# A change to a kernel

A Trainium2 kernel in raw Bass. Each change is traced through the code before it is run; then its result is given, and at the end why.

## The inputs

From the reference program:

~~~python
D_MODEL = 1024
BATCH = 1
SEQ = 256
DEPTH = 2
D_FF = 2816
MLA_HEADS = 4
MLA_Q_LORA = 384
MLA_KV_LORA = 256
MLA_NOPE = 128
MLA_ROPE = 64
MLA_V = 128
MLA_W = MLA_HEADS * MLA_V
MLSTM_HEADS = 4
MLSTM_DH = 128
MLSTM_W = MLSTM_HEADS * MLSTM_DH
MLSTM_CONV = 4
RET_HEADS = 4
RET_DH = 128
RET_W = RET_HEADS * RET_DH
N_BRANCH = 3
Q_BLOCK = 128
CHUNK = 128
ROPE_THETA = 10000.0
NORM_EPS = 1e-5
NEG_INF = -1e30
DN_ALPHA = (2 * DEPTH) ** 0.25
DN_BETA = (8 * DEPTH) ** -0.25
IN_SPLITS = (MLA_Q_LORA, MLA_KV_LORA, MLA_ROPE,
             MLSTM_W, MLSTM_W, MLSTM_W,
             MLSTM_HEADS, MLSTM_HEADS, MLSTM_W,
             RET_W, RET_W, RET_W, RET_W,
             N_BRANCH * D_MODEL)
IN_COLS = sum(IN_SPLITS)
kernel_name = 'hybrid_mla_mlstm_retention_macaron_deepnorm'
~~~

The reference program's inputs, by name, type and shape:

~~~text
x: float32 [1, 256, 1024]
positions: int32 [1, 256]
ffn1_w_gate: float32 [2, 1024, 2816]
ffn1_w_up: float32 [2, 1024, 2816]
ffn1_w_down: float32 [2, 2816, 1024]
ln1_g: float32 [2, 1024]
ln1_b: float32 [2, 1024]
w_in: float32 [2, 1024, 7880]
mla_q_norm_g: float32 [2, 384]
mla_w_uq: float32 [2, 384, 768]
mla_kv_norm_g: float32 [2, 256]
mla_w_ukv: float32 [2, 256, 1024]
mlstm_conv_w: float32 [2, 4, 1024]
mlstm_conv_b: float32 [2, 1024]
mlstm_gate_b: float32 [2, 8]
mlstm_norm_g: float32 [2, 512]
ret_norm_g: float32 [2, 512]
w_br_mla: float32 [2, 512, 1024]
w_br_mlstm: float32 [2, 512, 1024]
w_br_ret: float32 [2, 512, 1024]
gate_b: float32 [2, 3, 1024]
w_out: float32 [2, 1024, 1024]
ln2_g: float32 [2, 1024]
ln2_b: float32 [2, 1024]
ffn2_w_gate: float32 [2, 1024, 2816]
ffn2_w_up: float32 [2, 1024, 2816]
ffn2_w_down: float32 [2, 2816, 1024]
ln3_g: float32 [2, 1024]
ln3_b: float32 [2, 1024]
~~~

## The kernel

This version passes the check below. Parts that the changes do not touch are left out, as marked.

~~~python
from contextlib import ExitStack
import concourse.bass as bass
import numpy as np
from concourse import mybir
F32 = mybir.dt.float32
F32R = mybir.dt.float32r
I32 = mybir.dt.int32
ALU = mybir.AluOpType
ACT = mybir.ActivationFunctionType
AX = mybir.AxisListType
P = 128
DEPTH, SEQ, D_MODEL, D_FF = 2, 256, 1024, 2816
TT = SEQ // P
KC = D_MODEL // P
HEADS, DH = 4, 128
ROPE = 64
Q_LORA, KV_LORA = 384, 256
QC, VC = Q_LORA // P, KV_LORA // P
# ... lines 19 to 27 left out
UNIT = 2048
# ... lines 29 to 38 left out
LINE, ROW, SHIFT = 64, 512, 16
# ... lines 40 to 60 left out
def constants():
# ... lines 62 to 64 left out
    c[:, at["ident"]:at["ident"] + P] = np.eye(P)
    c[:, at["ones"]:at["ones"] + P] = 1.0
# ... lines 67 to 79 left out
    for n, half in enumerate((DH // 2, ROPE // 2)):
        c[:, at["invf"] + n] = np.float32(THETA) ** (-(i % half).astype(np.float32) / np.float32(half))
        c[:, at["sign"] + n] = np.where(i % (2 * half) < half, -1.0, 1.0)
# ... lines 83 to 86 left out
def build(nc, a):
    ctx = ExitStack()
    at = [nc.sbuf_base]
    def place(name, shape, dt, offset):
        return nc.alloc_sbuf_tensor_at(name, shape, dt, offset=offset)
    def sb(name, shape, dt=F32):
        nbytes = 4 * int(np.prod(shape[1:]))
        t = place(name, shape, dt, region(nbytes, LINE if nbytes >= 512 else 32))
        return t
    def region(nbytes, line=LINE):
        start = at[0] + line - 1 & -line
        at[0] = start + nbytes
        return start
    def sem(name):
        return ctx.enter_context(nc.semaphore(name))
    cst = sb("cst", [P, NCONST])
    par_all = sb("par_all", [P, DEPTH, NPAR])
    tables = sb("tables", [P, 4, SEQ])
    cos_r, sin_r, cos_m, sin_m = (tables[:, n, :] for n in range(4))
    r_raw = region(4 * RING * PITCH)
    raw, wlo = (place(name, [P, RING * PITCH], dt, r_raw) for name, dt in (("raw", F32), ("wlo", F32R)))
    whi = sb("whi", [P, RING * UNIT + 2 * SHIFT], F32R)
# ... lines 109 to 115 stand in the diff
    mv = sb("mv", [P, TT, 2])
    std = sb("std", [P, TT])
    rstd = sb("rstd", [P, TT])
    shift = sb("shift", [P, TT])
    mx = sb("mx", [P, HEADS, 2])
    rowsum = sb("rowsum", [P, HEADS, 2])
    rinv = sb("rinv", [P, HEADS, 2])
    a_col = sb("a_col", [P, 2, TT, HEADS])
    warm = sb("warm", [P, 1])
    assert at[0] <= nc.sbuf_top, (at[0], nc.sbuf_top)
    silu = place("silu", [P, 2 * SEQ], F32, r_u2)
# ... lines 127 to 133 stand in the diff
    usum = place("usum", [P, 2 * SEQ], F32, r_u2 + 14336)
    PADW = SEQ + CONV - 1
    conv_in = place("conv_in", [P, 8, PADW], F32, r_u2)
    rv = place("rv", [P, TT, HEADS * DH], F32, r_u2)
    rg = place("rg", [P, HEADS, TT, DH], F32, r_u2 + 4096)
    rot = place("rot", [P, 2 * SEQ], F32, r_u2 + 8320)
    rot_sw = place("rot_sw", [P, 2 * SEQ], F32, r_u2 + 10368)
    bc = place("bc", [P, HEADS, SEQ], F32, r_u2 + 12416)
    sc = place("sc", [P, 2, 384], F32, r_u2 + 16512)
    pt = place("pt", [P, 2, 384], F32, r_u2 + 19584)
    row_i = place("row_i", [HEADS, SEQ], F32, r_b + 5120)
    row_f = place("row_f", [HEADS, SEQ], F32, r_b + 6144)
# ... lines 146 to 151 left out
    hq = place("hq", [P, 2, 2, TT], F32, r_rows + 576)
    lat = place("lat", [P, QC + VC, SEQ], F32, r_y)
    lat_sq = place("lat_sq", [P, QC + VC, SEQ], F32, r_y + 5120)
    lhi = place("lhi", [P, QC + VC, SEQ], F32R, r_y + 10240)
    llo = place("llo", [P, QC + VC, SEQ], F32R, r_y + 15360)
    yhi = place("yhi", [P, 3, HEADS, SEQ], F32R, r_y)
    ylo = place("ylo", [P, 3, HEADS, SEQ], F32R, r_y + 12288)
# ... lines 159 to 166 stand in the diff
    v_mla = place("v_mla", [P, TT, HEADS * DH], F32, r_b + 11264)
    hn = place("hn", [P, 4, 2 * SEQ], F32, r_b)
    mo = place("mo", [P, HEADS, TT, DH], F32, r_b + 8192)
    lat_rs = place("lat_rs", [P, 2 * SEQ], F32, r_b + 13312)
    ml_qk = place("ml_qk", [P, 8, SEQ], F32, r_qk)
    merged = place("merged", [P, KC, SEQ], F32, r_qk)
    ml_v = place("ml_v", [P, TT, HEADS, DH + 1], F32, r_mv)
    gate = place("gate", [P, 4, SEQ], F32, r_mv)
    rq = place("rq", [P, HEADS, SEQ], F32, r_rq)
    rk = place("rk", [P, HEADS, SEQ], F32, r_rk)
    pos_i = place("pos_i", [P, SEQ], I32, r_y)
    pos_f = place("pos_f", [P, SEQ], F32, r_y + 1024)
    ang = place("ang", [P, SEQ], F32, r_y + 2048)
    turns = place("turns", [P, SEQ], F32, r_y + 3072)
    whole = place("whole", [P, SEQ], F32, r_y + 4096)
    ps = ctx.enter_context(nc.psum_tensor("ps", [P, 8, 512], F32))
# ... lines 183 to 188 left out
    ident, ones = C("ident"), C("ones")
    square_loaded, const_loaded = sem("square_loaded"), sem("const_loaded")
    x_loaded, out_stored = [sem(f"x_loaded{t}") for t in range(TT)], sem("out_stored")
# ... lines 192 to 194 left out
    angle_step, sin_ready, sign_ready = sem("angle_step"), sem("sin_ready"), sem("sign_ready")
    half_loaded = [sem(f"half_loaded{n}") for n in range(2)]
    half_hi, half_lo = sem("half_hi"), sem("half_lo")
    zeros_ready = sem("zeros_ready")
# ... lines 199 to 204 stand in the diff
    rows_lo, rows_up, rows_turned = sem("rows_lo"), sem("rows_up"), sem("rows_turned")
    x_lower, x_upper = sem("x_lower"), sem("x_upper")
    rows_scaled, out_ready = sem("rows_scaled"), sem("out_ready")
    tok_done, tok_silu, tok_hid = sem("tok_done"), sem("tok_silu"), sem("tok_hid")
    hid_turned = sem("hid_turned")
    x_hi, x_ready = sem("x_hi"), sem("x_ready")
# ... lines 211 to 223 left out
    log_f, g_row_ready, a_row_ready, m_row_ready = sem("log_f"), sem("g_row"), sem("a_row"), sem("m_row")
# ... lines 225 to 231 left out
    y_hi, y_lo = sem("y_hi"), sem("y_lo")
# ... lines 233 to 236 left out
    def load_no(n):
        own = [l * U_LAYER + MIX_BASE + 4 for l in range(DEPTH)]
        double = [l * U_LAYER + base + u for l in range(DEPTH) for base in FFN_BASE for u in range(2)]
# ... lines 240 to 267 left out
    def gate_no(l, w, j):
        return nth_ffn(l, w) * (NF - 1) + j
    def up_no(l, w, j):
# ... lines 271 to 276 stand in the diff
                + [2048] * (MIX_FIXED - 12 + MIX_LOOP + MIX_OUT))
    def size_of(n):
        k = n % U_LAYER - MIX_BASE
# ... lines 280 to 289 left out
    BANK = {n: 4 + i % 4 for i, n in enumerate(PROJ)} | {n: i % 4 for i, n in enumerate(SMALL)}
# ... lines 291 to 293 left out
    GATE_BANK, BRANCH_BANK = (4, 5), (6, 7)
# ... lines 295 to 297 left out
    def _(sp):
        for s, n in ((gates_ready, 1), (branch_added, 1)):
            sp.sem_inc(s, n)
        def load_x(t):
            sp.dma_start(z[:, t, :], a["x"][0, t * P:(t + 1) * P, :]).then_inc(x_loaded[t], 16)
        load_x(0)
        def load(n, src, shape):
            if n >= RING:
                sp.wait_ge(w_used, done_no(freed_by(n)))
            sp.dma_start(unit(raw, n).rearrange("p (a b) -> p a b", a=shape[0]), src)\
# ... lines 308 to 313 stand in the diff
            rows = slice(half * D_MODEL // 2, (half + 1) * D_MODEL // 2)
            load(l * U_LAYER + MIX_BASE + m, chunks(a["w_in"][l, rows, lo:lo + 512]), (KC // 2, 512))
        def ffn(l, w):
# ... lines 317 to 323 left out
            for u in range(2):
                dst = unit(raw, base + u).rearrange("p (k c n) -> p k c n", k=KC // 2, c=2)
                if base + u >= RING:
                    sp.wait_ge(w_used, done_no(freed_by(base + u)))
                if l == w == 0:
                    for part, loaded in ((slice(0, 2), half_loaded[u]), (slice(2, 4), w_loaded[u])):
                        kks = slice(4 * u + part.start, 4 * u + part.stop)
                        for c, src in enumerate(gate_up):
                            sp.dma_start(dst[:, part, c, :], src[:, kks, :]).then_inc(loaded, 16)
                    if u == 0:
                        load_x(1)
                else:
# ... lines 336 to 341 stand in the diff
            load(base + 3 * NF - 1, rows(NF - 1), (2, D_MODEL))
        def mixer(l):
            m0 = l * U_LAYER + MIX_BASE
# ... lines 345 to 349 left out
            sp.wait_ge(w_used, done_no(freed_by(n)))
            dst = unit(raw, n).rearrange("p (a b) -> p a b", a=KC)
            for c0, lo, width in ((0, 512, 192), (192, C_GATES, 32), (C2 - HEADS, C_GATES + HEADS, HEADS)):
                sp.dma_start(dst[:, :, c0:c0 + width], chunks(a["w_in"][l, :, lo:lo + width]))\
# ... lines 354 to 359 left out
            for m, c in ((12, C_RQ), (14, C_RK), (16, C_RV), (18, C_MO), (20, C_RG)):
                for i in range(2):
                    if c in (C_RV, C_MO, C_RG):
                        load_half(l, m + i, c, i)
# ... lines 364 to 369 stand in the diff
                    load(m0 + 24 + 6 * b + 3 * h, chunks(a["w_br"][l, b, :, 512 * h:512 * h + 512]), (HEADS, 512))
            for i in range(MIX_OUT):
                load(m0 + 40 + i, chunks(a["w_out"][l, 256 * i:256 * i + 256, :]), (2, D_MODEL))
        for l in range(DEPTH):
# ... lines 374 to 382 stand in the diff
            sp.dma_start(a["out"][0, t * P:(t + 1) * P, part], z[:, t, part]).then_inc(out_stored, 16)
        sp.wait_ge(out_stored, 2 * TT * 16)
    @block.gpsimd
    def _(pool):
# ... lines 387 to 389 left out
        pool.dma_start(pos_i[:, :], a["positions"][0, :].partition_broadcast(P)).then_inc(const_loaded, 16)
# ... lines 391 to 393 left out
        for n in range(4):
# ... lines 395 to 397 left out
            pool.tensor_scalar(ang[:, :], pos_f[:, :], C("invf", 1, n // 2), None, ALU.mult).then_inc(angle_step, 1)
            pool.wait_ge(angle_step, s0 + 1)
            pool.tensor_scalar(turns[:, :], ang[:, :], 1 / TWO_PI, quarter, ALU.mult, ALU.add).then_inc(angle_step, 1)
            pool.wait_ge(angle_step, s0 + 2)
            pool.tensor_scalar(turns[:, :], turns[:, :], ROUND, None, ALU.add).then_inc(angle_step, 1)
            pool.wait_ge(angle_step, s0 + 3)
            pool.tensor_scalar(turns[:, :], turns[:, :], ROUND, None, ALU.subtract).then_inc(angle_step, 1)
            for i, part in enumerate((PI_A, PI_B, PI_C)):
                pool.wait_ge(angle_step, s0 + 4 + 2 * i)
                pool.tensor_scalar(whole[:, :], turns[:, :], part, None, ALU.mult).then_inc(angle_step, 1)
# ... lines 408 to 410 left out
            pool.tensor_scalar(ang[:, :], ang[:, :], quarter * TWO_PI, None, ALU.add).then_inc(angle_step, 1)
# ... lines 412 to 414 left out
        for n in (1, 3):
            pool.tensor_scalar(tables[:, n, :], tables[:, n, :], C("sign", 1, n // 2), None,
                               ALU.mult).then_inc(sign_ready, 1)
    @block.scalar
    def _(act):
        def hi(n):
# ... lines 421 to 424 left out
            act.activation(unit(whi, n), unit(raw, n), ACT.Copy).then_inc(w_hi, 1)
        def ffn(l, w):
            base = l * U_LAYER + FFN_BASE[w]
            nth = nth_ffn(l, w)
            def tile_silu(t):
                if t == 0:
                    act.wait_ge(tok_done, nth + 1)
# ... lines 432 to 434 left out
            def gate_of(j):
# ... lines 436 to 438 left out
                act.activation(halves(gsum[:, :]), ps[:, FFN_GATE:FFN_GATE + 2, SEQ:], ACT.Copy).then_inc(gate_part, 1)
            def silu_of(j):
# ... lines 441 to 443 left out
                else:
                    act.wait_ge(tok_hid, tile_no(nth, 1))
                act.activation(silu[:, :], gsum[:, :], ACT.Silu).then_inc(silu_done, 1)
            def up_of(j):
                act.wait_ge(w_used, done_no(base + 3 * j))
                act.activation(halves(usum[:, :]), ps[:, FFN_UP:FFN_UP + 2, SEQ:], ACT.Copy).then_inc(up_part, 1)
# ... lines 450 to 465 left out
        def scale_x(stage, t):
            act.wait_ge(rows_turned, half_no(stage, t, 1))
            tok = slice(t * P, (t + 1) * P)
# ... lines 469 to 476 left out
            last.then_inc(x_upper, 1)
        def layer_norm(l, w):
            turn = l * 3 + w
            act.activation(warm[:, :], C("eps", 1), ACT.Sqrt)
            for t in range(TT):
                act.wait_ge(ln_var, tile_no(turn, t))
# ... lines 483 to 486 left out
                act.wait_ge(ln_shift, tile_no(turn, t))
# ... lines 488 to 490 left out
        def mixer(l):
# ... lines 492 to 551 left out
            for i in range(4):
                act.wait_ge(w_used, done_no(m0 + 5 + i))
                act.activation(conv_in[:, 2 * i:2 * i + 2, CONV - 1:PADW], halves(ps[:, BANK[f"qk{i}"], :]),
                               ACT.Copy).then_inc(conv_copied, 1)
# ... lines 556 to 614 left out
            for t in range(TT):
# ... lines 616 to 620 left out
            for t in range(TT):
                gates(rg, t, f"rg{t}", ACT.Silu).then_inc(rg_ready, 1)
            head_std(1)
            for b in range(3):
                turn = l * 3 + b
                for h in range(2):
                    for i in range(3):
# ... lines 628 to 631 left out
                        act.wait_ge(branch_added, turn * 4 + (2 + i if h else 1))
                        if b == h == 0:
                            act.wait_ge(ml_summed, l * 4 + 4)
                        for c in range(2):
# ... lines 636 to 641 stand in the diff
            part = half * UNIT // 2, UNIT // 2
            act.wait_ge(w_loaded[n] if half else half_loaded[n], 32)
            act.activation(unit(whi, n, *part), unit(raw, n, *part), ACT.Copy).then_inc(w_hi if half else half_hi, 1)
        act.dma_start(cst[:, 0:2 * P], a["consts"][:, 0:2 * P]).then_inc(square_loaded, 16)
# ... lines 646 to 652 left out
        for l in range(DEPTH):
# ... lines 654 to 662 left out
    def _(dve):
# ... lines 664 to 666 left out
        def ffn(l, w):
            base = l * U_LAYER + FFN_BASE[w]
            nth = nth_ffn(l, w)
            def tile_product(t):
                dve.wait_ge(tok_silu, tile_no(nth, t))
                part = slice(t * SEQ, (t + 1) * SEQ)
                dve.scalar_tensor_tensor(out=hid[:, part], in0=ps[:, TILE_BANK[t], SEQ:], scalar=0.5 / ALPHA,
                                         in1=silu[:, part], op0=ALU.mult, op1=ALU.mult).then_inc(tok_hid, 1)
            def tile_split():
                dve.wait_ge(hid_turned, nth + 1)
# ... lines 677 to 679 left out
            def gate_sum(j):
                dve.wait_ge(gate_part, gate_no(l, w, j))
                dve.tensor_tensor(halves(gsum[:, :]), ps[:, FFN_GATE:FFN_GATE + 2, 0:SEQ], halves(gsum[:, :]), ALU.add)\
                   .then_inc(gate_summed, 1)
            def product(j):
                if j < NF - 1:
                    dve.wait_ge(up_part, up_no(l, w, j))
                    dve.tensor_tensor(halves(usum[:, :]), ps[:, FFN_UP:FFN_UP + 2, 0:SEQ], halves(usum[:, :]), ALU.add)\
# ... lines 688 to 695 left out
                dve.scalar_tensor_tensor(out=hid[:, :], in0=up, scalar=0.5 / ALPHA, in1=silu[:, :],
                                         op0=ALU.mult, op1=ALU.mult).then_inc(prod_done, 1)
# ... lines 698 to 705 left out
                                  ALU.subtract).then_inc(hid_lo, 1)
            if nth:
                lo(base + 2)
            tile_product(0)
# ... lines 710 to 715 stand in the diff
                lo(base + 3 * j + 2)
                gate_sum(j)
                if base + 3 * j + 3 < N_UNITS:
                    lo(base + 3 * j + 3)
                product(j)
# ... lines 721 to 732 stand in the diff
            if stage == 0:
                last = dve.tensor_copy(xf[:, 0:4, tok], ps[:, 4, :].rearrange("p (k n) -> p k n", k=4))
            else:
                l, w = (stage - 1) // 3, (stage - 1) % 3
                for k in range(4):
                    last = dve.tensor_scalar(xf[:, k, tok], ps[:, 4, k * P:(k + 1) * P], par_col(l, "ln_g", 8 * w + k),
                                             par_col(l, "ln_b", 8 * w + k), ALU.mult, ALU.add)
            last.then_inc(x_lower, 1)
            dve.wait_ge(x_lower, tile_no(stage, t))
            split_x(stage, t, 0)
        def layer_norm(l, w):
            turn = l * 3 + w
            last_turn = turn == 3 * DEPTH - 1
            def measure(b):
                if b < 3:
                    dve.wait_ge(y_bank, turn * 3 + (b + 1))
# ... lines 749 to 751 left out
            def aggregate(t):
                dve.wait_ge(ln_stats, turn * 4 + (2 * t + 2))
                dve.bn_aggr(mv[:, t, :], flat(stats[:, t, :, :])).then_inc(ln_var, 1)
            def invert(t):
                dve.wait_ge(ln_std, tile_no(turn, t))
# ... lines 757 to 763 stand in the diff
                        invert(t)
                    part = slice(512 * c, 512 * c + 512)
                    dve.scalar_tensor_tensor(out=z[:, t, part], in0=ps[:, 2 * t + c, :], scalar=mv[:, t, 0:1],
                                             in1=g_row[:, part], op0=ALU.subtract, op1=ALU.mult).then_inc(rows_scaled, 1)
                for c in range(2):
                    part = slice(512 * c, 512 * c + 512)
                    dve.wait_ge(rows_scaled, 2 * t + c + 1)
                    dve.scalar_tensor_tensor(out=z[:, t, part], in0=z[:, t, part], scalar=rstd[:, t:t + 1],
                                             in1=b_row[:, part], op0=ALU.mult, op1=ALU.add).then_inc(out_ready, 1)
            def normalise(t):
                dve.scalar_tensor_tensor(out=shift[:, t:t + 1], in0=mv[:, t, 0:1], scalar=-1.0, in1=rstd[:, t:t + 1],
                                         op0=ALU.mult, op1=ALU.mult).then_inc(ln_shift, 1)
                dve.tensor_scalar(z[:, t, 0:512], ps[:, 2 * t, :], mv[:, t, 0:1], rstd[:, t:t + 1],
                                  ALU.subtract, ALU.mult).then_inc(rows_lo, 1)
# ... lines 778 to 785 left out
                store_rows(1)
                return
            invert(0)
# ... lines 789 to 800 stand in the diff
        def mixer(l):
            m0 = l * U_LAYER + MIX_BASE
            def stt(out, in0, scalar, op0, in1, op1):
                return dve.scalar_tensor_tensor(out=out, in0=in0, scalar=scalar, in1=in1, op0=op0, op1=op1)
            def rotate(r, dst, cos, sin, n=2):
# ... lines 806 to 810 left out
                dve.tensor_tensor(wide(rot), wide(rot), factors[0], ALU.mult)
                dve.tensor_tensor(wide(rot_sw), wide(rot_sw), factors[1], ALU.mult).then_inc(rot_parts, 1)
                dve.wait_ge(rot_parts, l * 6 + (r + 1))
                if dst is None:
                    for i in range(2):
                        r_h = slice(ROPE * i, ROPE * i + ROPE)
                        last = dve.tensor_tensor(q_rope[r_h, i::2, :], wide(rot)[r_h], wide(rot_sw)[r_h], ALU.add)
                    last.then_inc(rotated, 1)
                else:
                    dve.tensor_tensor(dst, wide(rot), wide(rot_sw), ALU.add).then_inc(rotated, 1)
            def conv(i):
                dve.wait_ge(conv_copied, l * 4 + (i + 1))
                dve.wait_ge(conv_pad, l + 1)
                for n, tap in enumerate(range(CONV - 1, -1, -1)):
                    for c, j in enumerate((2 * i, 2 * i + 1)):
                        col = par_col(l, "conv_w", 8 * tap + j)
                        shifted = conv_in[:, j, tap:tap + SEQ]
                        if n == 0:
                            dve.tensor_scalar(ml_qk[:, j, :], shifted, col, par_col(l, "conv_b", j),
                                              ALU.mult, ALU.add).then_inc(conv_tap, 1)
                        else:
                            dve.wait_ge(conv_tap, l * 32 + (8 * i + 2 * (n - 1) + c + 1))
                            stt(ml_qk[:, j, :], shifted, col, ALU.mult, ml_qk[:, j, :], ALU.add).then_inc(conv_tap, 1)
            def scores(h):
# ... lines 835 to 837 left out
                stt(sc[:, h % 2, :], ps[:, BANK[f"S{h}"], 0:384], MLA_SCALE, ALU.mult, C("mask"),
                    ALU.add).then_inc(s_masked, 1)
                dve.wait_ge(s_masked, l * 4 + (h + 1))
                for q, (c0, c1) in enumerate(((0, P), (P, 3 * P))):
# ... lines 842 to 844 left out
                dve.tensor_scalar(mx[:, h, :], mx[:, h, :], -1.0, None, ALU.mult).then_inc(s_negmax, 1)
            def probs(h):
# ... lines 847 to 849 left out
                for q, (c0, c1) in enumerate(((0, P), (P, 3 * P))):
# ... lines 851 to 853 left out
            def split_y(n, src):
# ... lines 855 to 857 left out
                dve.tensor_tensor(lo_p, src, hi_p.bitcast(F32), ALU.subtract).then_inc(y_lo, 1)
# ... lines 859 to 861 left out
            def args(h):
# ... lines 863 to 870 left out
                stt(sc[:, h % 2, SEQ:384], bc[:, h, P:SEQ], a_col[:, 0, 1, h:h + 1], ALU.subtract,
                    C("pmask", P, SEQ), ALU.add).then_inc(decay_arg, 1)
            def weigh(h):
                dve.wait_ge(ml_scored, l * 4 + (h + 1))
                dve.wait_ge(decay_ready, l * 4 + (h + 1))
                stt(sc[:, h % 2, :], ps[:, BANK[f"mS{h}"], 0:384], HEAD_SCALE, ALU.mult, sc[:, h % 2, :],
                    ALU.mult).then_inc(ml_probs, 1)
            def ml_scale(n):
                for i in range(2):
                    den = ps[:, BANK[f"mpv{2 * n + i}"], DH::SEQ]
                    dve.wait_ge(ml_summed, l * 4 + (2 * n + i + 1))
                    stt(hq[:, n, i, :], den, -1.0, ALU.mult, a_col[:, 1, :, 2 * n + i], ALU.max).then_inc(den_step, 1)
# ... lines 883 to 889 left out
                for i in range(2):
                    num = halves(ps[:, BANK[f"mpv{2 * n + i}"], :])[:, :, 0:DH]
                    dve.tensor_tensor(halves(hn[:, n, i * SEQ:(i + 1) * SEQ]), num,
                                      hq[:, n, i, :].unsqueeze(2).broadcast_to([P, TT, DH]), ALU.mult)\
                       .then_inc(h_scaled, 1)
            def head_rows(n, k):
                return hn[:, n, k * DH:(k + 1) * DH] if n < 2 else ps[:, BANK[f"rpv{n - 2}"], k * DH:(k + 1) * DH]
# ... lines 897 to 910 left out
            def head_norm(n):
                dve.wait_ge(h_rstd, l * 2 + (n // 2 + 1))
                for k in range(4):
                    last = dve.tensor_scalar(hn[:, n, k * DH:(k + 1) * DH], head_rows(n, k), hmv[:, n, k, 0:1],
                                             hsd[:, n, k:k + 1], ALU.subtract, ALU.mult)
# ... lines 916 to 919 left out
                dve.tensor_tensor(hn[:, n, :], hn[:, n, :], gates, ALU.mult).then_inc(h_ready, 1)
            def gain_out(n):
                dve.wait_ge(h_turned, l * 4 + (n + 1))
                for i in range(2):
                    hd = 2 * (n % 2) + i
                    src, g = ps[:, BANK[f"hT{n}"], i * SEQ:(i + 1) * SEQ], par_col(l, "ml_g" if n < 2 else "rt_g", hd)
                    last = dve.tensor_scalar(yhi[:, 1 + n // 2, hd, :], src, g, None, ALU.mult)
                last.then_inc(y_hi, 1)
                dve.wait_ge(y_hi, l * 6 + (n + 3))
                for i in range(2):
                    hd = 2 * (n % 2) + i
                    src, g = ps[:, BANK[f"hT{n}"], i * SEQ:(i + 1) * SEQ], par_col(l, "ml_g" if n < 2 else "rt_g", hd)
                    last = stt(ylo[:, 1 + n // 2, hd, :], src, g, ALU.mult, yhi[:, 1 + n // 2, hd, :].bitcast(F32),
                               ALU.subtract)
                last.then_inc(y_lo, 1)
            def ret_probs(h):
# ... lines 936 to 938 left out
                stt(pt[:, h % 2, :], ps[:, BANK[f"rS{h}"], 0:384], HEAD_SCALE, ALU.mult,
                    C("decay", 384, 384 * h), ALU.mult).then_inc(rt_probs, 1)
            dve.memset(conv_in[:, :, 0:CONV - 1], 0.0).then_inc(conv_pad, 1)
            for i in range(2):
# ... lines 943 to 948 stand in the diff
            for t in range(TT):
                dve.tensor_copy(ml_v[:, t, :, 0:DH], ps[:, BANK[f"mv{t}"], :].rearrange("p (h d) -> p h d", h=HEADS))\
                   .then_inc(v_copied, 1)
            lo(m0 + 5)
            for i in range(3):
                part = slice(2 * i, min(2 * i + 2, QC + VC))
                dve.wait_ge(lat_copied, l * 3 + (i + 1))
                dve.tensor_tensor(lat_sq[:, part, :], lat[:, part, :], lat[:, part, :],
                                  ALU.mult).then_inc(lat_squared, 1)
                dve.wait_ge(lat_squared, l * 3 + (i + 1))
                c, more = ((0, 1), (0, 2), (3, 4))[i]
                dve.tensor_tensor(lat_sq[:, c, :], lat_sq[:, c, :], lat_sq[:, more, :], ALU.add).then_inc(lat_added, 1)
# ... lines 961 to 967 left out
            for c in range(QC + VC):
                g = par_col(l, "q_g", c) if c < QC else par_col(l, "kv_g", c - QC)
                last = stt(lat[:, c, :], lat[:, c, :], g, ALU.mult,
                           lat_rs[:, 0:SEQ] if c < QC else lat_rs[:, SEQ:], ALU.mult)
# ... lines 972 to 986 left out
            for t in range(TT):
# ... lines 988 to 991 left out
            stt(row_t[:, :], row_f[:, :], -1.0, ALU.mult, row_f[:, :], ALU.max).then_inc(f_abs, 1)
# ... lines 993 to 1001 left out
            dve.tensor_tensor_scan(row_t[:, :], row_f[:, :], row_m[:, SEQ:], 0.0, ALU.add,
                                   ALU.add).then_inc(g_row_ready, 1)
# ... lines 1004 to 1009 left out
            dve.tensor_tensor(row_t[:, :], row_t[:, :], row_m[:, 0:SEQ], ALU.add).then_inc(gm_row_ready, 1)
# ... lines 1011 to 1019 left out
            dve.tensor_copy(a_col[:, :, :, :].rearrange("p c t h -> p (c t h)"),
                            ps[:, BANK["aT"], 0:2 * TT * HEADS]).then_inc(a_copied, 1)
# ... lines 1022 to 1057 left out
            for b in range(3):
                turn = l * 3 + b
                for h in range(2):
# ... lines 1061 to 1070 left out
                    dve.wait_ge(gates_ready, turn * 4 + (2 * h + 3))
                    for c in range(2):
                        part = gate[:, 2 * c:2 * c + 2, :]
                        dst = merged[:, 4 * h + 2 * c:4 * h + 2 * c + 2, :]
# ... lines 1075 to 1080 left out
                    for c in range(2):
                        if b:
                            dst = merged[:, 4 * h + 2 * c:4 * h + 2 * c + 2, :]
                            dve.wait_ge(gate_used, l * 8 + (4 * b + 2 * h + c - 3))
                            dve.wait_ge(branch_added, turn * 4 + (2 * h + c - 2))
                            dve.tensor_tensor(dst, dst, gate[:, 2 * c:2 * c + 2, :], ALU.add).then_inc(branch_added, 1)
                    if b == 2:
                        for i in (2 * h, 2 * h + 1):
                            part = slice(2 * i, 2 * i + 2)
                            dve.wait_ge(branch_added, turn * 4 + (i + 2))
                            dve.tensor_copy(mhi[:, part, :], merged[:, part, :]).then_inc(m_hi, 1)
# ... lines 1092 to 1097 left out
        def lo_half(n, half):
            part = half * UNIT // 2, UNIT // 2
# ... lines 1100 to 1103 left out
            dve.tensor_tensor(unit(wlo, n, *part), unit(raw, n, *part), unit(whi, n, *part).bitcast(F32),
                              ALU.subtract).then_inc(w_lo if half else half_lo, 1)
        scale_x(0, 0)
        lo_half(0, 0)
        dve.wait_ge(x_upper, 1)
# ... lines 1109 to 1111 left out
        dve.wait_ge(x_upper, 2)
# ... lines 1113 to 1126 left out
    def _(pe):
# ... lines 1128 to 1133 left out
        def turn_rows(stage, t):
            if stage == 0:
                pe.wait_ge(x_loaded[t], 16)
            else:
                pe.wait_ge(rows_lo, tile_no(stage - 1, t))
            if t:
                pe.wait_ge(x_lower, tile_no(stage, 0))
            for k in range(KC):
                if k == 4:
                    if stage:
                        pe.wait_ge(rows_up, tile_no(stage - 1, t))
                    if t:
                        pe.wait_ge(x_upper, tile_no(stage, 0))
# ... lines 1147 to 1152 left out
        def seed(t, half):
            for k in range(4 * half, 4 * half + 4):
                pe.matmul(ps[:, 2 * t + half, (k % 4) * P:(k % 4 + 1) * P], xf[:, k, t * P:(t + 1) * P],
                          ident, is_transpose=True, start=k % 4 == 0, stop=True, skip_group_check=True)
# ... lines 1157 to 1169 left out
        def tile_columns(out, n, kk, x_kk, t, start, stop):
            wh, wl = slot(n, out.shape[1])
            tok = slice(t * P, (t + 1) * P)
# ... lines 1173 to 1178 left out
        def wide_part(bank, n):
            wh = slot(n, FB)[0]
            cols = slice((bank % 2) * P, (bank % 2 + 1) * P)
            for kk in range(KC):
                pe.matmul(ps[:, bank, :], wh[:, kk, cols], xpair[:, kk, :, :],
                          start=kk == 0, stop=kk == KC - 1, skip_group_check=True)
        def low_part(bank, n):
            wl = slot(n, FB)[1]
            cols = slice((bank % 2) * P, (bank % 2 + 1) * P)
            for kk in range(KC):
                last = pe.matmul(ps[:, bank, 0:SEQ], wl[:, kk, cols], xhi[:, kk, :],
                                 start=False, stop=kk == KC - 1, skip_group_check=True)
# ... lines 1191 to 1197 left out
        def tokens(k, bank, kk, t_hi, t_lo, start, stop):
            wh, wl = slot(k, D_MODEL)
            cols = slice(512 * (bank % 2), 512 * (bank % 2) + 512)
            for i, (x, w) in enumerate(((t_hi, wh), (t_hi, wl), (t_lo, wh))):
                last = pe.matmul(ps[:, bank, :], x, w[:, kk, cols], start=start and i == 0, stop=stop and i == 2,
                                 skip_group_check=True)
            return last
        def chunks_of(t_hi, t_lo):
            def pick(kk, t):
                part = slice(kk * SEQ + t * P, kk * SEQ + (t + 1) * P)
                return t_hi[:, part], t_lo[:, part]
# ... lines 1209 to 1214 left out
        def last_rows(n, pick, stage):
            for bank in range(4):
                for kk in range(2):
                    if bank == 2 and kk == 0:
                        tile_rows(n - 1, 1, pick[0]).then_inc(w_used, 1)
                        if stage < 3 * DEPTH:
# ... lines 1221 to 1225 left out
        def ffn(l, w):
            base = l * U_LAYER + FFN_BASE[w]
            stage = l * 3 + 2 * w
            nth = nth_ffn(l, w)
# ... lines 1230 to 1237 stand in the diff
                    pe.wait_ge(half_hi, u + 1)
                    pe.wait_ge(x_hi, half_no(stage, t, u))
                    tile_pass(out, wh, xhi, t, kks[0:2], first, start=u == 0)
                    pe.wait_ge(x_ready, half_no(stage, t, u))
# ... lines 1242 to 1254 left out
                pe.wait_ge(x_hi, half_no(stage, t, u))
                tile_pass(out, wh, xhi, t, kks, first, start=u == 0)
                pe.wait_ge(x_ready, half_no(stage, t, u))
# ... lines 1258 to 1268 left out
            for j in range(1, NF):
# ... lines 1270 to 1273 left out
                else:
                    pe.wait_ge(tok_hid, tile_no(nth, 0))
                paired(FFN_GATE, gate).then_inc(w_used, 1)
                pe.wait_ge(w_hi, done_no(up))
                if j == 1:
                    pe.wait_ge(tok_hid, tile_no(nth, 1))
                    for c in range(2):
                        for t in range(TT):
                            last = pe.transpose(ps[:, FFN_UP + 1, c * SEQ + t * P:c * SEQ + (t + 1) * P],
                                                hid[:, t * SEQ + c * P:t * SEQ + (c + 1) * P], ident)
# ... lines 1284 to 1290 left out
                else:
                    pe.wait_ge(up_summed, up_no(l, w, j - 1))
                    if j < NF - 1:
                        paired(FFN_UP, up).then_inc(w_used, 1)
                    else:
                        pe.wait_ge(w_lo, done_no(up))
# ... lines 1297 to 1302 stand in the diff
                    tile_rows(down, 1, pick).then_inc(w_used, 1)
            pe.wait_ge(w_lo, done_no(down + 1))
            pe.wait_ge(hid_lo, step_no(l, w, NF - 1))
            last_rows(down + 1, (pick, chunks_of(hhi_last, hlo_last)), stage + 1)
        def mixer(l):
# ... lines 1308 to 1312 left out
            def values_half(m, jobs, half):
                pe.wait_ge(w_lo, done_no(m0 + m))
                for t, job in enumerate(jobs):
                    for kk in range(KC // 2):
                        last = tile_columns(ps[:, BANK[job], :], m0 + m, kk, half * KC // 2 + kk, t,
                                            half == kk == 0, half == 1 and kk == KC // 2 - 1)
# ... lines 1319 to 1321 left out
            def mla_scores(h):
                out = ps[:, BANK[f"S{h}"], :]
                for q, (lo_c, hi_c, n) in enumerate(((0, P, P), (P, 3 * P, SEQ))):
                    tok = slice(q * P, (q + 1) * P)
                    pe.matmul(out[:, lo_c:hi_c], q_nope[:, h, tok], k_nope[:, h, 0:n], start=True, stop=False)
                    last = pe.matmul(out[:, lo_c:hi_c], q_rope[:, h, tok], k_rope[:, 0:n], start=False, stop=True)
                last.then_inc(s_done, 1)
            def mla_turn(h):
                pe.wait_ge(s_probs, l * 4 + (h + 1))
                for src in range(3):
                    last = pe.transpose(ps[:, BANK[f"T{h}"], src * P:(src + 1) * P],
                                        sc[:, h % 2, src * P:(src + 1) * P], ident)
                last.then_inc(p_turned, 1)
            def values(out, v, h, probs):
                cols = slice(h * DH, (h + 1) * DH)
# ... lines 1337 to 1347 left out
            def ret_values(p):
                for i in range(2):
                    pe.wait_ge(rt_probs, l * 4 + (2 * p + i + 1))
                    outs = [ps[:, BANK[f"rpv{p}"], (2 * i + t) * DH:(2 * i + t + 1) * DH] for t in range(TT)]
                    cols = slice((2 * p + i) * DH, (2 * p + i + 1) * DH)
                    last = token_values(outs, pt[:, i, :], [rv[:, t, cols] for t in range(TT)])
# ... lines 1354 to 1362 left out
            def ml_values(h):
                outs = [ps[:, BANK[f"mpv{h}"], t * SEQ:t * SEQ + DH + 1] for t in range(TT)]
                pe.wait_ge(ml_probs, l * 4 + (h + 1))
                token_values(outs, sc[:, h % 2, :], [ml_v[:, t, h, :] for t in range(TT)]).then_inc(ml_summed, 1)
# ... lines 1367 to 1369 left out
                    last = pe.matmul(ps[:, BANK[f"bc{p}"], i * SEQ:(i + 1) * SEQ], C("sel", P, (2 * p + i) * P),
                                     rows_all[:, 0:SEQ], start=True, stop=True)
                last.then_inc(bc_done, 1)
# ... lines 1373 to 1379 stand in the diff
                wh, wl = slot(m0 + half, 512)
                pe.wait_ge(w_lo, done_no(m0 + half))
                pe.wait_ge(x_hi, half_no(stage, t, half))
                tile_pass(out, wh, xhi, t, kks, first, start=half == 0)
                if t == 0 and half == 1:
                    turn_rows(stage, 1)
                pe.wait_ge(x_ready, half_no(stage, t, half))
                tile_pass(out, wh, xlo, t, kks, first)
                return tile_pass(out, wl, xhi, t, kks, first, stop=half == 1)
# ... lines 1389 to 1396 left out
            features(ps[:, BANK["c2"], 0:SEQ], m0 + 4, C2, slice(0, P), x_h, x_l, KC)
            last = features(ps[0:C2 - P, BANK["c2"], SEQ:], m0 + 4, C2, slice(P, C2), x_h, x_l, KC)
# ... lines 1399 to 1402 left out
            pe.matmul(ps[:, BANK["rms"], 0:SEQ], ones, lat_sq[:, 0, :], start=True, stop=True)
            pe.matmul(ps[:, BANK["rms"], SEQ:], ones, lat_sq[:, QC, :], start=True, stop=True).then_inc(lat_summed, 1)
# ... lines 1405 to 1412 left out
            for i in range(2):
# ... lines 1414 to 1420 left out
                features(ps[:, BANK["qr"], i * SEQ:(i + 1) * SEQ], k, 384, slice(2 * P, 3 * P), q_h, q_l, QC)\
# ... lines 1422 to 1435 left out
            for t in (1, 0):
# ... lines 1437 to 1440 left out
                tok = slice(t * P, (t + 1) * P)
# ... lines 1442 to 1463 left out
            pe.wait_ge(y_lo, l * 6 + 1)
# ... lines 1465 to 1491 left out
            pe.wait_ge(y_lo, l * 6 + 2)
# ... lines 1493 to 1517 left out
            for b in range(3):
                turn = l * 3 + b
                for h in range(2):
                    for i in range(2):
                        k = m0 + 22 + 6 * b + 3 * h + i
                        pe.wait_ge(w_lo, done_no(k))
                        pe.wait_ge(gates_ready, turn * 4 + (2 + i if h else 1))
# ... lines 1525 to 1530 left out
                    k = m0 + 24 + 6 * b + 3 * h
                    pe.wait_ge(w_lo, done_no(k))
                    if h and b:
                        pe.wait_ge(gate_used, l * 8 + (4 * b - 2))
                    elif h:
                        pe.wait_ge(branch_added, turn * 4 + 3)
                        pe.matmul(ps[:, BRANCH_BANK[0], 0:SEQ], ones, xf[:, 0, :], start=True, stop=True)
                    else:
                        pe.wait_ge(branch_added, turn * 4 + 1)
                        pe.wait_ge(rg_ready, l * 2 + 2)
                        pe.wait_ge(y_lo, l * 6 + (2 * b + 2))
                    for c in range(4):
                        last = features(ps[:, BRANCH_BANK[c // 2], (c % 2) * SEQ:(c % 2 + 1) * SEQ], k, 512,
                                        slice(c * P, (c + 1) * P), lambda kk: yhi[:, b, kk, :],
# ... lines 1545 to 1548 left out
                    return mhi[:, 2 * i + kk, t * P:(t + 1) * P], mlo[:, 2 * i + kk, t * P:(t + 1) * P]
                return pick
            for i in range(MIX_OUT):
                k = m0 + 40 + i
# ... lines 1553 to 1561 stand in the diff
                    last = tile_rows(k, 1, merged_chunks(i))
                    last.then_inc(w_used, 1)
            last_rows(k, (merged_chunks(MIX_OUT - 2), merged_chunks(MIX_OUT - 1)), stage + 1)
        pe.wait_ge(square_loaded, 16)
        fill(7)
        turn_rows(0, 0)
        for l in range(DEPTH):
# ... lines 1569 to 1572 left out
def lay_out(inputs):
# ... lines 1574 to 1577 left out
    uq = np.asarray(inputs["mla_w_uq"]).reshape(DEPTH, Q_LORA, 2, 2, DH + ROPE)
    a["mla_w_uq"] = np.concatenate([uq[..., :DH].reshape(DEPTH, Q_LORA, 2, 2 * DH),
                                    uq[..., DH:].reshape(DEPTH, Q_LORA, 2, 2 * ROPE)], axis=3)\
        .reshape(DEPTH, Q_LORA, -1)
    ln = [[np.asarray(inputs[f"ln{i}_{c}"]) for c in "gb"] for i in (1, 2, 3)]
    a["ln_rows"] = np.stack([np.stack(pair, axis=1) for pair in ln], axis=1)
    def columns(v):
        return np.asarray(v).reshape(DEPTH, -1, P).transpose(0, 2, 1)
    def rows_as_column(v, row):
        out = np.zeros((DEPTH, P, 1), np.float32)
# ... lines 1588 to 1590 left out
    parts = dict(
# ... lines 1592 to 1594 left out
        conv_w=columns(np.asarray(inputs["mlstm_conv_w"]).reshape(DEPTH, -1)),
        conv_b=columns(inputs["mlstm_conv_b"]),
        ml_g=columns(inputs["mlstm_norm_g"]), rt_g=columns(inputs["ret_norm_g"]),
        gate_b=columns(np.asarray(inputs["gate_b"]).reshape(DEPTH, -1)),
# ... lines 1599 to 1603 left out
def kernel(**inputs):
# ... lines 1605 to 1610 left out
    a["out"] = nc.dram_tensor("out", (1, SEQ, D_MODEL), F32, kind="ExternalOutput").ap()
# ... lines 1612 to 1614 left out
~~~

## The check

Each version is built for the chip and then run in the instruction-level simulator with its race detector on. The run must end, and the outputs must be finite and agree with the reference within bounds. A version can fail by a data race, a semaphore race, a deadlock, NaN or inf, wrong values, a read of memory that it has not written, or a refusal by the build. The simulator fills memory that was never written with NaN and refuses most reads of bytes that still belong to an earlier tile. The race detector takes semaphore waits and drains, with what follows from them, as order. Queue order serves between TensorE's matmuls and transposes, except in the row-tile case below; on another engine it does not order a compute instruction's write after an earlier compute instruction's read, whatever the distance. It also counts as data races, when nothing orders them, two engines on one PSUM bank and 32-partition quadrant, reads included; two matmuls from different row tiles of one tiling mode into one bank and quadrant; and two Pool instructions in which different Q7 cores both read or both write the same 16 partitions, the cores being counted from each operand's start partition. A wait on an engine's compute instruction covers its earlier compute instructions. Most reads of SBUF or PSUM bytes last written under another tensor's name are refused, padding included.

## Change 1, to the kernel above

~~~diff
--- before.py
+++ after.py
@@ -109,7 +109,9 @@
     region(ROW - LINE)
     xpair = sb("xpair", [P, KC, 2, SEQ], F32R)
     xhi, xlo = xpair[:, :, 0, :], xpair[:, :, 1, :]
-    xf = sb("xf", [P, KC, SEQ])
+    r_xf = region(4 * KC * SEQ)
+    xf = place("xf", [P, KC, SEQ], F32, r_xf)
+    resid = place("resid", [P, TT, D_MODEL], F32, r_xf)
     r_rows, r_y, r_b, r_qk, r_rq, r_rk = (region(n) for n in (3072, 24576, 15360, 8192, 4096, 4096))
     r_u2, r_mv = region(22656), region(4 * TT * HEADS * (DH + 1))
     stats = sb("stats", [P, TT, 2, 6])
@@ -127,7 +129,7 @@
     hid = place("hid", [P, 2 * SEQ], F32, r_u2 + 2048)
     hhi = place("hhi", [P, 2 * SEQ], F32R, r_u2 + 4096)
     hlo = place("hlo", [P, 2 * SEQ], F32R, r_u2 + 6144)
-    z = place("z", [P, TT, D_MODEL], F32, r_u2)
+    z = place("z", [P, TT, D_MODEL], F32, r_rq)
     hhi_last = place("hhi_last", [P, 2 * SEQ], F32R, r_u2 + 8192)
     hlo_last = place("hlo_last", [P, 2 * SEQ], F32R, r_u2 + 10240)
     gsum = place("gsum", [P, 2 * SEQ], F32, r_u2 + 12288)
@@ -159,8 +161,8 @@
     mhi = place("mhi", [P, KC, SEQ], F32R, r_y)
     mlo = place("mlo", [P, KC, SEQ], F32R, r_y + 12288)
     q_rope = place("q_rope", [P, HEADS, SEQ], F32, r_y + 20480)
-    g_row = place("g_row", [P, D_MODEL], F32, r_y)
-    b_row = place("b_row", [P, D_MODEL], F32, r_y + 4096)
+    g_row = place("g_row", [P, D_MODEL], F32, r_b)
+    b_row = place("b_row", [P, D_MODEL], F32, r_b + 4096)
     k_rope = place("k_rope", [P, SEQ], F32, r_b)
     q_nope = place("q_nope", [P, HEADS, SEQ], F32, r_b + 1024)
     k_nope = place("k_nope", [P, HEADS, SEQ], F32, r_b + 7168)
@@ -199,6 +201,8 @@
     silu_done, prod_done, hid_hi, hid_lo = sem("silu_done"), sem("prod_done"), sem("hid_hi"), sem("hid_lo")
     gate_part, up_part, gate_summed, up_summed = sem("gate_part"), sem("up_part"), sem("gate_summed"), sem("up_summed")
     rows_loaded = sem("rows_loaded")
+    gain_rows, seeded = sem("gain_rows"), sem("seeded")
+    resid_ready = sem("resid_ready")
     y_bank = sem("y_bank")
     ln_stats, ln_var, ln_std = sem("ln_stats"), sem("ln_var"), sem("ln_std")
     ln_rstd, ln_shift = sem("ln_rstd"), sem("ln_shift")
@@ -271,6 +275,8 @@
         return nth_ffn(l, w) * (NF - 2) + j
     def tile_no(stage, t):
         return stage * TT + t + 1
+    def seeded_by(l, w):
+        return 8 * l + (0, 4, 6)[w]
     def half_no(stage, t, half):
         return (stage * TT + t) * 2 + half + 1
     MIX_SIZE = ([2048] * 4 + [KC * C2] + [2048] * 4 + [QC * 384] * 2 + [VC * 1024]
@@ -308,6 +314,9 @@
               .then_inc(w_loaded[n % RING], 16)
         def chunks(src):
             return src.rearrange("(k p) n -> p k n", p=P)
+        def load_rows(l, w):
+            for i, dst in enumerate((g_row, b_row)):
+                sp.dma_start(dst[:, :], a["ln_rows"][l, w, i, :].partition_broadcast(P)).then_inc(rows_loaded, 16)
         def load_in(l, m, lo, n):
             load(l * U_LAYER + MIX_BASE + m, chunks(a["w_in"][l, :, lo:lo + n]), (KC, n))
         def load_half(l, m, lo, half):
@@ -336,6 +345,8 @@
                     for c, src in enumerate(gate_up):
                         sp.dma_start(dst[:, :, c, :], src[:, 4 * u:4 * u + 4, :]).then_inc(w_loaded[(base + u) % RING], 16)
             for j in range(1, NF):
+                if j == 4:
+                    load_rows(l, 2 * w)
                 load(base + 3 * j - 1, cols(wg, j), (KC, FB))
                 load(base + 3 * j, cols(wu, j), (KC, FB))
                 load(base + 3 * j + 1, rows(j - 1), (2, D_MODEL))
@@ -364,6 +375,8 @@
                     else:
                         load_in(l, m + i, c + 256 * i, 256)
             for b in range(3):
+                if b == 2:
+                    load_rows(l, 1)
                 for h in range(2):
                     for i in range(2):
                         load_in(l, 22 + 6 * b + 3 * h + i, C_GL + b * D_MODEL + 512 * h + 256 * i, 256)
@@ -374,9 +387,6 @@
             ffn(l, 0)
             mixer(l)
             ffn(l, 1)
-        sp.wait_ge(x_ready, half_no(3 * DEPTH - 1, 1, 1))
-        for i, dst in enumerate((g_row, b_row)):
-            sp.dma_start(dst[:, :], a["ln_rows"][DEPTH - 1, 2, i, :].partition_broadcast(P)).then_inc(rows_loaded, 16)
         for half in range(2 * TT):
             t, part = half // 2, slice(512 * (half % 2), 512 * (half % 2) + 512)
             sp.wait_ge(out_ready, half + 1)
@@ -636,6 +646,13 @@
                             last = act.activation(gate[:, 2 * i + c, :], ps[:, GATE_BANK[i], c * SEQ:(c + 1) * SEQ],
                                                   ACT.Sigmoid, bias=par_col(l, "gate_b", KC * b + 4 * h + 2 * i + c))
                         last.then_inc(gates_ready, 1)
+                if b == 1:
+                    act.wait_ge(resid_ready, l + 1)
+                    act.wait_ge(y_lo, l * 6 + 6)
+                    for t in range(TT):
+                        for c in range(2):
+                            act.activation(ps[:, 2 * t + c, :], resid[:, t, 512 * c:512 * c + 512],
+                                           ACT.Copy).then_inc(seeded, 1)
             hi(m0 + 44)
             hi(m0 + 45)
         def hi_half(n, half):
@@ -710,6 +727,8 @@
             lo(base + 3)
             tile_product(1)
             lo(base + 4)
+            if nth:
+                seed_ffn(3 * l + 2 * w - 1)
             for j in range(1, NF):
                 if j == 1:
                     tile_split()
@@ -721,12 +740,33 @@
                 split(j)
                 if base + 3 * j + 4 < N_UNITS:
                     lo(base + 3 * j + 4)
-        def split_x(stage, t, half):
+        def high_x(stage, t, half):
             part, tok = slice(4 * half, 4 * half + 4), slice(t * P, (t + 1) * P)
             dve.tensor_copy(xhi[:, part, tok], xf[:, part, tok]).then_inc(x_hi, 1)
+        def low_x(stage, t, half):
+            part, tok = slice(4 * half, 4 * half + 4), slice(t * P, (t + 1) * P)
             dve.wait_ge(x_hi, half_no(stage, t, half))
             dve.tensor_tensor(xlo[:, part, tok], xf[:, part, tok], xhi[:, part, tok].bitcast(F32),
                               ALU.subtract).then_inc(x_ready, 1)
+        def split_x(stage, t, half):
+            high_x(stage, t, half)
+            low_x(stage, t, half)
+        def scale_rows(turn):
+            dve.wait_ge(rows_loaded, 32 * (turn + 1))
+            for t in range(TT):
+                dve.tensor_tensor(z[:, t, :], z[:, t, :], g_row[:, :], ALU.mult).then_inc(gain_rows, 1)
+        def seed_ffn(turn):
+            scale_rows(turn)
+            for t in range(TT):
+                dve.wait_ge(gain_rows, tile_no(turn, t))
+                dve.tensor_tensor(ps[:, 2 * t:2 * t + 2, :], z[:, t, :].rearrange("p (a b) -> p a b", a=2),
+                                  b_row[:, :].rearrange("p (a b) -> p a b", a=2), ALU.add).then_inc(seeded, 1)
+        def keep_residual(turn):
+            scale_rows(turn)
+            for t in range(TT):
+                dve.wait_ge(gain_rows, tile_no(turn, t))
+                last = dve.tensor_tensor(resid[:, t, :], z[:, t, :], b_row[:, :], ALU.add)
+            last.then_inc(resid_ready, 1)
         def scale_x(stage, t):
             dve.wait_ge(rows_turned, half_no(stage, t, 0))
             tok = slice(t * P, (t + 1) * P)
@@ -757,7 +797,7 @@
                 dve.reciprocal(rstd[:, t:t + 1], std[:, t:t + 1]).then_inc(ln_rstd, 1)
                 dve.wait_ge(ln_rstd, tile_no(turn, t))
             def store_rows(t):
-                dve.wait_ge(rows_loaded, 32)
+                dve.wait_ge(rows_loaded, 32 * (turn + 1))
                 dve.wait_ge(ln_var, tile_no(turn, t))
                 for c in range(2):
                     if c:
@@ -789,12 +829,13 @@
             normalise(0)
             scale_x(turn + 1, 0)
             measure(2)
-            dve.wait_ge(x_upper, tile_no(turn + 1, 0))
-            split_x(turn + 1, 0, 1)
             measure(3)
             aggregate(1)
+            dve.wait_ge(x_upper, tile_no(turn + 1, 0))
+            high_x(turn + 1, 0, 1)
             invert(1)
             normalise(1)
+            low_x(turn + 1, 0, 1)
             scale_x(turn + 1, 1)
             dve.wait_ge(x_upper, tile_no(turn + 1, 1))
             split_x(turn + 1, 1, 1)
@@ -943,6 +984,7 @@
                 dve.memset(q_rope[ROPE * i:ROPE * i + ROPE, 1 - i::2, :], 0.0)
             lo(m0 + 2)
             lo(m0 + 3)
+            keep_residual(3 * l)
             lo(m0 + 4)
             dve.memset(ml_v[:, :, :, DH:], 1.0).then_inc(ones_set, 1)
             dve.wait_ge(w_used, done_no(m0 + 1))
@@ -1230,8 +1272,9 @@
             def tile_half(t, u):
                 out, kks, first = ps[:, TILE_BANK[t], :], range(4 * u, 4 * u + 4), 4 * u
                 wh, wl = slot(base + u, 512)
-                pe.wait_ge(x_upper if u else x_lower, tile_no(stage, t))
-                seed(t, u)
+                if stage == 0:
+                    pe.wait_ge(x_upper if u else x_lower, tile_no(stage, t))
+                    seed(t, u)
                 if stage == t == 0:
                     if u == 0:
                         fill(2)
@@ -1297,6 +1340,8 @@
                         two_chunks(FFN_UP, up).then_inc(w_used, 1)
                 pe.wait_ge(w_lo, done_no(down))
                 pe.wait_ge(hid_lo, step_no(l, w, j - 1))
+                if j == 1 and stage:
+                    pe.wait_ge(seeded, seeded_by(l, 2 * w))
                 pick = chunks_of(hhi, hlo)
                 tile_rows(down, 0, pick)
                 if j < NF - 1:
@@ -1373,7 +1418,8 @@
             def head_turn(n):
                 pe.wait_ge(h_ready, l * 4 + (n + 1))
                 for k in range(4):
-                    last = pe.transpose(ps[:, BANK[f"hT{n}"], k * P:(k + 1) * P], hn[:, n, k * DH:(k + 1) * DH], ident)
+                    last = pe.matmul(ps[:, BANK[f"hT{n}"], k * P:(k + 1) * P], hn[:, n, k * DH:(k + 1) * DH], ident,
+                                     is_transpose=True, start=k == 0, stop=True, skip_group_check=True)
                 last.then_inc(h_turned, 1)
             def first_values(t, half):
                 out, kks, first = ps[:, BANK[f"mv{t}"], :], range(4 * half, 4 * half + 4), 4 * half
@@ -1553,9 +1599,7 @@
                 pe.wait_ge(w_lo, done_no(k))
                 pe.wait_ge(m_lo, l * 4 + (i + 1))
                 if i == 0:
-                    for t in range(TT):
-                        seed(t, 0)
-                        seed(t, 1)
+                    pe.wait_ge(seeded, seeded_by(l, 1))
                 if i < MIX_OUT - 1:
                     last = tile_rows(k, 0, merged_chunks(i))
                 if i < MIX_OUT - 2:
~~~

### Trace

1. The hunks in order.
 - `xf` becomes a `place` at `r_xf`, and a new `resid` [P, TT, D_MODEL] takes the same 8192 bytes.
 - `z` moves from `r_u2` to `r_rq`, covering `rq` and `rk`.
 - `g_row`/`b_row` move from `r_y` to `r_b` and `r_b + 4096`.
 - Semaphores `gain_rows`, `seeded`, `resid_ready`, and `seeded_by`.
 - SP: `load_rows` at j == 4 of each ffn and at b == 2 of each mixer; the tail load with its `x_ready` wait goes.
 - ACT: after b == 1 it copies `resid` into banks 0-3.
 - DVE: `seed_ffn`, `scale_rows`, `keep_residual`; `split_x` is cut in two; `store_rows` waits for 32 * (turn + 1); `layer_norm` is reordered; `keep_residual(3 * l)` comes after `lo(m0 + 3)`.
 - PE: `seed` only at stage 0; `seeded` waits; `head_turn` uses `start=k == 0`; the mixer's seed matmuls go.

2. Semaphore counts. `scale_rows` runs for turns 0 (mixer 0), 1 (ffn 0,1), 2 (ffn 1,0), 3 (mixer 1) and 4 (ffn 1,1), adding 2 each time. `tile_no(turn, t)` = 2·turn + t + 1 gives 1, 2, then 3, 4, up to 9, 10, so it agrees. `seeded` gets 4 from ACT in mixer 0, then 2, 2, 4, 2 for totals 4, 6, 8, 12, 14. `seeded_by` gives 4, 6, 8, 12, 14 for (0,1), (0,2), (1,0), (1,1), (1,2). `rows_loaded` rises by 32 per load, six loads, and turn 5 waits for 192. All counts match.

3. Does an ACT or DVE seed in PSUM get added to, or overwritten? The Trainium skill's PSUM page says such writes do not touch the `has_written` bits, and a matmul without `first_mm` adds only where the bit is set. For an ffn, banks 0-3 were last filled by whole 512-column accumulations, leaving every column set; the printed transposes of normalised rows are read from bank 4. For the mixer, the old `pe.transpose` calls would each clear the bank, leaving only 128 set columns. The new `start=k == 0` clears once and then sets all 512 columns, since an fp32 transpose sets its bits. The exact numbers of the `hT` banks are in left-out lines; what is printed is consistent with the seed.

4. Is `z` still whole when `seed_ffn` or `keep_residual` multiplies it? At the end of `layer_norm`, DVE waits for `x_upper` of tile 1. ACT raises it after `act.wait_ge(rows_turned, ...)`, so ACT's own upper-half writes and PE's reads of `z` are behind it. PE took the lower half through `rows_lo`, so DVE's own writes are covered too. In the ffn the printed scratch buffers sit at `r_u2`, away from `r_rq`. In the mixer `rq`/`rk` come later, after DVE waits such as `lat_squared`, on an instruction behind `keep_residual`. That closes.

5. Can the mixer overwrite `b_row` (bytes 4096-8191 of `r_b`) while `keep_residual` reads it? `row_i` and `row_f` lie at 5120 and 6144. The gate columns come from unit `m0 + 4`, whose low part `lo(m0 + 4)` follows `keep_residual`, and its increment covers earlier DVE work. Closed for the printed uses.

6. Can `load_rows(l, 2 * w)` overwrite rows that `seed_ffn` still reads? Before it, SP loaded `base + 10`. Raw and `whi` cost over 16 KiB a unit beside roughly 125 KiB of other buffers, so six units would not fit. The freed unit is then `base + 5` or later. PE's earlier unit `base + 4` waits for `seeded` at j == 1, so the seeds have been made. For `load_rows(l, 1)`, the new bytes cover `hn`, whose last reader is `head_turn(3)`; its call site relative to the freed unit (about `m0 + 28`) is left out, so this stays undecided.

7. Split reorder: `high_x(turn + 1, 0, 1)` raises `x_hi`, then `invert(1)` and `normalise(1)` run, then `low_x` waits `half_no(stage, 0, 1)`. Increment order is unchanged and no PE wait is needed in between for `normalise(1)`. Closed.

8. Who reads the `xf` bytes after `resid` is written? `keep_residual` writes `resid[:, t, :]` for t = 0, 1, all 8192 bytes. DVE's own earlier reads of `xf` are covered by the `gain_rows` wait, so the write itself is ordered after them. ACT's reads go under `resid`, behind `resid_ready`. The `seed` readers of `xf` are now limited to stage 0. One printed reader in the mixer is untouched by the diff:
 `elif h: pe.wait_ge(branch_added, turn * 4 + 3)` and then `pe.matmul(ps[:, BRANCH_BANK[0], 0:SEQ], ones, xf[:, 0, :], start=True, stop=True)`.

9. Running it: l = 0, b = 0, h = 1 takes the `elif`, since `h and b` is false. `xf[:, 0, :]` is 256 fp32, bytes 0-1023 of `r_xf`. The last writer of `xf` is the stage-1 scaling in `layer_norm(0, 0)`. After it, `keep_residual(0)` writes `resid[:, 0, :]`, bytes 0-4095, which includes all of them.

10. Could the matmul come before that write, or could something rewrite `xf` in between? PE has just passed `pe.wait_ge(w_lo, done_no(k))` with k = m0 + 27, and DVE raised that after `lo(m0 + 4)` and so after `keep_residual`. The order is therefore fixed with `resid` first. The next printed writer of `xf` is `scale_x` of the following layer norm, after the mixer. The matmul thus reads, under `xf`, bytes last written under `resid`. Its product appears to be filler, since the branch columns start afresh in the same bank, so finite wrong numbers would probably not spread; the read is nevertheless one the check refuses.

11. Weighing: counts, bits and the printed `z` and row orders hold; the load over `hn` rests on unseen lines. The stale `xf` read happens on every schedule in the first mixer, before the b == 1 seed. The forecast is a refused read of another tensor's bytes.

Verdict before the run: it reads memory that it has not written, or goes out of bounds (chance of passing: 4 in 100).

### Result

The version read memory that it had not written, or went out of bounds.

~~~text
RuntimeError: Attempt to read data for sbuf tensor xf_56 (id: 13) accessed memory that's potentially conflicting with
  - resid_57 (line 91, 
~~~

## Trying a fix

Steps 8 to 10 found this: the message's tensor `xf_56` is what the `elif h` matmul reads as `xf[:, 0, :]`, and `resid_57` is what `keep_residual` wrote there. The message is cut after "line 91". The filler needs an operand whose own name owns the bytes.

~~~diff
--- before.py
+++ after.py
@@ -1581,5 +1581,5 @@
                     elif h:
                         pe.wait_ge(branch_added, turn * 4 + 3)
-                        pe.matmul(ps[:, BRANCH_BANK[0], 0:SEQ], ones, xf[:, 0, :], start=True, stop=True)
+                        pe.matmul(ps[:, BRANCH_BANK[0], 0:SEQ], ones, resid[:, 0, 0:SEQ], start=True, stop=True)
                     else:
                         pe.wait_ge(branch_added, turn * 4 + 1)
~~~

The matmul now reads the same 1024 bytes under `resid`, finite and already written: the `w_lo` wait for m0 + 27 covers `keep_residual`. Shape, dtype, bank and counts stay, and the next layer norm writes `xf` only after later TensorE work. What could still fail was hidden so far: `load_rows(l, 1)` over `hn`, or the bits of banks 0 to 3, both resting on left-out lines. A pass is more likely than not. Chance of passing: 72 in 100.

The patched version passed the check.

The run confirms the reader: only its operand changed, and the refusal is gone; the patched version was not run on a chip. The patch quiets the check while the program does the same as before: the matmul reads the same bytes at the same place in the order, now under their owner's name. It adds no wait and gives up nothing of the change. No other printed place needs mending, and the pass does not prove each hunk alone.

## Why change 1 failed

The rule comes from the check's statement: most reads of bytes last written under another tensor's name are refused, and this matmul's read was. Before the change no `resid` lay on these bytes, so they were still `xf`'s when the `elif h` matmul read them. No wait protected that read from a second name, and none was needed.

A chip would not be harmed: it would read identical bytes in both versions, and the passing outputs show that the product does no damage there (chip not run).

The trace in hindsight. The forecast was right. Steps 8 to 10 decided it and hold.

The pass with the single operand changed shows no failure in that run from the doubt left open in step 6, the load over `hn`, or from the bank bits in step 3; the same code stands in the patched version.

Step 6's freed unit rests on `freed_by`, which is left out, and step 4's order for `rq`/`rk` partly on left-out lines. Step 10's view of the product as filler was a guess, borne out in so far as the patched version multiplies the same bytes and its outputs agree with the reference.

To carry over. When a new tensor is laid over an old one's bytes, search every remaining read of the old name, warm-up or filler matmuls included, and check which name last wrote those bytes.
